# A change to a kernel

A Trainium2 kernel in Tile for eight cores. Each change is traced through the code before it is run; then its result is given, and at the end why.

## The inputs

From the reference program:

~~~python
D_MODEL = 1024
BATCH = 1
SEQ = 1024
DEPTH = 2
HEAD_DIM = 64
A_HEADS = 4
A_WIDTH = A_HEADS * HEAD_DIM
DILATED_PATTERNS = ((128, 1), (512, 4), (2048, 16))
ALIBI_MAX_EXP = 8.0
B_HEADS = 6
B_Q_RANK = 256
B_KV_RANK = 128
B_NOPE = 64
B_ROPE = 32
B_V = 64
B_QK = B_NOPE + B_ROPE
B_WIDTH = B_HEADS * B_V
C_HEADS = 6
C_KV_HEADS = 2
C_WIDTH = C_HEADS * HEAD_DIM
C_KV_WIDTH = C_KV_HEADS * HEAD_DIM
MIX_WIDTH = A_WIDTH + B_WIDTH + C_WIDTH
GRID_W = 64
ROPE_THETA = 10000.0
Q_BLOCK = 128
NORM_EPS = 1e-6
MASK_VALUE = -1e30
IN_SPLITS = (A_WIDTH, A_WIDTH, A_WIDTH, A_WIDTH,
             B_Q_RANK, B_KV_RANK, B_ROPE, B_WIDTH,
             C_WIDTH, C_KV_WIDTH, C_KV_WIDTH, C_WIDTH)
IN_COLS = sum(IN_SPLITS)
kernel_name = 'hybrid_dilated_mla_axial_gqa_encoder'
_drawn_inputs = setup_float32
def setup_float32(seed: int = 0) -> dict:
    key = jax.random.key(0)
    ks = jax.random.split(key, 16)
    def nrm(k, shape, scale):
        return jax.random.normal(k, shape, jnp.float32) * scale
    def gain(k, shape):
        return 1.0 + 0.02 * jax.random.normal(k, shape, jnp.float32)
    return {
        'x': jax.random.normal(ks[0], (BATCH, SEQ, D_MODEL), jnp.float32),
        'norm_g': gain(ks[1], (DEPTH, D_MODEL)),
        'w_in': nrm(ks[2], (DEPTH, D_MODEL, IN_COLS), D_MODEL ** -0.5),
        'a_q_norm_g': gain(ks[3], (DEPTH, HEAD_DIM)),
        'a_k_norm_g': gain(ks[4], (DEPTH, HEAD_DIM)),
        'b_q_lat_norm_g': gain(ks[5], (DEPTH, B_Q_RANK)),
        'b_kv_lat_norm_g': gain(ks[6], (DEPTH, B_KV_RANK)),
        'w_b_q_up': nrm(ks[7], (DEPTH, B_Q_RANK, B_HEADS * B_QK), B_Q_RANK ** -0.5),
        'w_b_kv_up': nrm(ks[8], (DEPTH, B_KV_RANK, B_HEADS * (B_NOPE + B_V)), B_KV_RANK ** -0.5),
        'b_q_norm_g': gain(ks[9], (DEPTH, B_QK)),
        'b_k_norm_g': gain(ks[10], (DEPTH, B_QK)),
        'c_q_norm_g': gain(ks[11], (DEPTH, HEAD_DIM)),
        'c_k_norm_g': gain(ks[12], (DEPTH, HEAD_DIM)),
        'w_out': nrm(ks[13], (DEPTH, MIX_WIDTH, D_MODEL), MIX_WIDTH ** -0.5),
    }
def setup_float32(seed=0):
    import zlib
    import numpy as np
    out = dict(_drawn_inputs(seed))
    spreads = {}
    factors = {'norm_g': 8.0,
     'a_q_norm_g': 8.0,
     'a_k_norm_g': 8.0,
     'b_q_lat_norm_g': 8.0,
     'b_kv_lat_norm_g': 8.0,
     'b_q_norm_g': 8.0,
     'b_k_norm_g': 8.0,
     'c_q_norm_g': 8.0,
     'c_k_norm_g': 8.0}
    for name, (base, spread) in spreads.items():
        noise = np.random.default_rng([zlib.crc32(name.encode()), seed]).standard_normal(out[name].shape)
        drawn = base * np.exp(spread * noise) if base else spread * noise
        out[name] = jnp.asarray(drawn.astype(out[name].dtype))
    for name, factor in factors.items():
        out[name] = (out[name] * factor).astype(out[name].dtype)
    return out
def setup_inputs():
    return {k: jnp.asarray(v).astype(jnp.bfloat16) for k, v in setup_float32(0).items()}
~~~

## The kernel

This version passes the check below. Parts that the changes do not touch are left out, as marked.

~~~python
import numpy as np
import concourse.bass as bass
import concourse.tile as tile
from concourse import mybir
F32 = mybir.dt.float32
F16 = mybir.dt.float16
BF16 = mybir.dt.bfloat16
ACT = mybir.ActivationFunctionType
ALU = mybir.AluOpType
AX = mybir.AxisListType
GROUPS = [list(range(8))]
EPS = 1e-6
MANUAL = (mybir.EngineType.PE, mybir.EngineType.Activation, mybir.EngineType.DVE, mybir.EngineType.Pool)
PLAN = {
    0: """
        KC KC KC KC KC KC QC KC QC KC QC KB KC QB QC QC QC H0 QA KB QC KB QB QC QA QC KB KB QB SC2 QA KB MC2 QA KB QA SC3 MC3 QA QB KA QB KA KB QB ZC2
        KA YC2 KB KB KB KA KB QB QB TC3 KB KA KB XC3 KA TC2 SC1 tC3 MC1 SC0 KA KB KB xC3 QB XC2 KA QB MC0 KB KA KB QA SC5 QB MC5 tC2 QB ZC0 QB YC0 b1
        QA xC2 GC VC3 SC4 QB GC TC1 GA QA MC4 QB QB GC tC1 GC QB QA b3 GB GA FC3 ZC4 VC2 XC1 xC1 TC0 b0 YC4 QB KB GA KB QB TC4 b2 GA QB XC0 GB SA1 VC1
        QB tC0 XC4 QB tC4 QB MA1 FC2 xC0 QB SB3 xC4 tC5 MB3 SB2 TC5 MB2 XC5 SA0 VC0 ZB2 xC5 MA0 FC0 SB1 YB2 TB3 EA1 tB3 GB FC1 VC5 VC4 MB1 FC5 SB0 XB3
        MB0 TA1 TB2 SB5 FC4 xB3 VB3 XA1 GB tB2 ZB0 EA0 MB5 VA1 SB4 XB2 YB0 MB4 p567 xB2 q567 TB0 XB0 SA2 TB1 ZB4 YB4 MA2 tB1 FB3 EA2 XB1 VB2 SA3 TA2
        tB0 H xB1 FA1 MA3 XA2 TB5 VB1 FB2 TA0 xB0 FB1 VB0 o567 VA2 XA0 FB0 tB5 EA3 VA0 XB5 TA3 XA3 xB5 FA2 TB4 tB4 XB4 FA0 VA3 p23 xB4 FA3 VB5 VB4 FB4
        q23 p01 FB5 q01 o23 p4 q4 o01 o4
# ... lines 23 to 32 left out
NEG = -30000.0
def input_shard_spec():
    return {"x": (None, ("core_a", "core_b", "hbm"), None)}
# ... lines 36 to 39 left out
    def f(d):
        d = np.abs(d)
        cnt = (d <= 64) * 1.0 + ((d % 4 == 0) & (d <= 256)) + (d % 16 == 0)
        with np.errstate(divide="ignore"):
            m = np.where(cnt > 0, np.log(np.maximum(cnt, 1)), NEG)
        return m, -d.astype(np.float64)
# ... lines 46 to 50 left out
    def cs(pos):
        a = (pos.astype(np.float32)[:, None] * fr.astype(np.float32)[None, :]).astype(np.float64)
        c, s = np.cos(a), np.sin(a)
        return np.concatenate([c, c], 1), np.concatenate([-s, s], 1)
    cb, sb = cs(tt)
    cr, sr = cs(tt // 64)
    cc, sc = cs(tt % 64)
    rope = np.concatenate([cb, sb, cr, cc, sr, sc], 1).astype(np.float32)
    return bt, ids, rope
def kernel(tc, ins, outs):
# ... lines 61 to 68 left out
    with ExitStack() as es:
# ... lines 70 to 72 left out
        sp = es.enter_context(tc.sbuf_pool(name="work", bufs=2))
        pp = es.enter_context(tc.psum_pool(name="ps", bufs=1))
        def tmp(*shape):
            n = int(np.prod(shape))
            t = sp.tile([128, 576], F32, name="tmp", tag="tmp", bufs=4)
            v = t[:, 0:n]
            if len(shape) == 2:
                v = v.rearrange("p (a b) -> p a b", a=shape[0])
            return v
        def bank(tag, bufs, dt):
            return pp.tile([128, 512] if dt == F32 else [128, 1024], dt, name="ps" + tag, tag=tag, bufs=bufs)
        def psS(dt=F32):
            return bank("S", 3, dt)
        def psT(dt=F32):
            return bank("T", 2, dt)
        turn = [0]
        def psX(dt=F16):
            return bank("X", 1, dt)
        def psO(dt=F32):
            return bank("O", 2, dt)
        def psP():
            turn[0] += 1
            return psX() if turn[0] % 3 == 0 else psO(F16)
        wz = cp.tile([128, 512], BF16, name="wz", tag="xx2")
# ... lines 97 to 99 left out
        for _ in range(13):
            nc.tensor.matmul(wu[:], lhsT=wz[:, 0:128], rhs=wz[:], start=True, stop=True)
        dstA = kp.tile([128, 8 * (512 + 260)], F16, name="dstA")
        dstA2 = kp.tile([128, 8 * 512], F16, name="dstA2")
        dstC = kp.tile([128, 8 * (256 + 130)], F16, name="dstC")
        dstC2 = kp.tile([128, 8 * 256], F16, name="dstC2")
        dstBh = kp.tile([128, 8 * 1024], F16, name="dstBh")
        dstBl = kp.tile([128, 8 * 768], F16, name="dstBl")
        dstBv = kp.tile([128, 8 * 390], F16, name="dstBv")
        nc.vector.memset(dstA2[64:128], 0.0)
        nc.scalar.copy(out=dstC2[64:128].rearrange("p (a b) -> p a b", a=4), in_=wz[64:128].unsqueeze(1).to_broadcast([64, 4, 512]))
        def after(later, earlier):
            tc.add_manual_dep(later.ins, earlier if isinstance(earlier, str) else earlier.ins.name,
                              mybir.DependencyInfo(mybir.DependencyClass.Sync, mybir.DependencyReason.DATA), reason="order")
        def collective(n, outs_):
            return tc.collective(replica_groups=GROUPS, shared_outs=outs_, sems=n)
        dsts = [t[:] for t in (dstC, dstC2, dstA, dstA2, dstBh, dstBl, dstBv)]
        entry0 = ExitStack()
        cc0 = entry0.enter_context(collective(3, dsts))
        ready0 = list(cc0.barrier_signals)[0].name
        nc.scalar.preload_act_table_set("natural_log_exp_and_others")
        xbf = cp.tile([128, 1024], BF16, name="xbf", tag="xx")
        nc.sync.dma_start(out=xbf[:], in_=ins["x"][0])
        ng = {}
        def load_ng(l, eng):
            ng[l] = cp.tile([128, 1024], BF16, name=f"ng{l}", tag="ng")
            eng.dma_start(out=ng[l][:], in_=ins["norm_g"][l:l + 1, :].to_broadcast([128, 1024]))
        load_ng(0, nc.sync)
        ids = cp.tile([128, 128], F16, name="ids")
        nc.scalar.dma_start(out=ids[:], in_=ids_d[:])
        ident = ids[:]
        identb = cp.tile([128, 128], BF16, name="identb")
        gains = {}
        def load_gain(n, w, eng):
            t = cp.tile([128, 2, w], BF16, name="g_" + n)
            d = eng.dma_start(out=t[:], in_=ins[n][:, :].unsqueeze(0).to_broadcast([128, 2, w]))
            if n in ("a_q_norm_g", "b_q_lat_norm_g"):
                seq(d, ready0)
            gains[n] = t
        RNG = {"KC": (2208, 2464), "B": (1024, 1440), "KA": (256, 768), "QC": (1824, 2208), "QA": (0, 256),
               "GC": (2464, 2848), "GA": (768, 1024), "GB": (1440, 1824)}
        GOFF = {"GC": 0, "GA": 384, "GB": 640}
        gtile = {}
        def load_w(l, names, dep=None):
            r = {}
            win = ins["w_in"][l].rearrange("(k p) c -> p k c", p=128)
            def dma(o, i):
                d = nc.sync.dma_start(out=o, in_=i)
                if dep is not None:
                    after(d, dep)
            for n in names:
                if n == "kvup":
                    t = wp.tile([128, 768], BF16, name="w_kvup")
                    dma(t[:], ins["w_b_kv_up"][l])
                elif n == "qup":
                    t = wp.tile([128, 2, 576], BF16, name="w_qup")
                    dma(t[:], ins["w_b_q_up"][l].rearrange("(k p) c -> p k c", p=128))
                elif n == "out":
                    t = wp.tile([128, 8, 1024], BF16, name="w_o", tag="G16")
                    dma(t[:], ins["w_out"][l].rearrange("(k p) c -> p k c", p=128))
                elif n in GOFF:
                    a, b = RNG[n]
                    if l not in gtile:
                        gtile[l] = wp.tile([128, 8, 1024], BF16, name="w_G", tag="G16")[:]
                    t = gtile[l][:, :, GOFF[n]:GOFF[n] + b - a]
                    dma(t, win[:, :, a:b])
                else:
                    a, b = RNG[n]
                    t = wp.tile([128, 8, b - a], BF16, name="w_" + n)
# ... lines 169 to 173 left out
        def seq(later, earlier):
            tc.add_manual_dep(later.ins, earlier if isinstance(earlier, str) else earlier.ins.name,
                              mybir.DependencyInfo(mybir.DependencyClass.NoSync, mybir.DependencyReason.DATA), reason="order")
        W0 = load_w(0, ["KC"])
        pid = nc.sync.partition_id()
        rope = cp.tile([128, 192], F32, name="rope")
        nc.sync.dma_start(out=rope[:], in_=rope_d[bass.ds(pid * 128, 128), :])
        W0.update(load_w(0, ["QC", "B"]))
        for n, w in (("c_k_norm_g", 64), ("c_q_norm_g", 64), ("b_kv_lat_norm_g", 128), ("b_k_norm_g", 96), ("b_q_norm_g", 96),
                     ("a_k_norm_g", 64), ("a_q_norm_g", 64), ("b_q_lat_norm_g", 256)):
            load_gain(n, w, nc.scalar if n[0] == "c" else nc.gpsimd)
        bt = cp.tile([128, 4, 8, 128], F32, name="bt")
        def bc(ap, shape):
            return ap.to_broadcast(shape)
        tabs = {}
        def make_tabs(l, dep=None, order=None, parts="CBA"):
            def gtt(**kw):
                i = nc.gpsimd.tensor_tensor(**kw)
                if dep is not None:
                    after(i, dep)
                if order is not None:
                    seq(i, order)
            for qk in "kq" if "C" in parts else "":
                cg = cp.tile([128, 64], F32, name=f"cgC{qk}{l}", tag=f"cgC{qk}")
                sg = cp.tile([128, 64], F32, name=f"sgC{qk}{l}", tag=f"sgC{qk}")
                g = gains[f"c_{qk}_norm_g"][:, l, :]
                gtt(out=cg[:], in0=rope[:, 64:128], in1=g, op=ALU.mult)
                gv = g.rearrange("p (a b c) -> p a b c", a=2, b=2)
                sv = sg[:].rearrange("p (a b c) -> p a b c", a=2, b=2)
                rv = rope[:, 128:192].rearrange("p (a b c) -> p a b c", a=2, b=2)
                for b in range(2):
                    gtt(out=sv[:, :, b, :], in0=rv[:, :, b, :], in1=gv[:, :, 1 - b, :], op=ALU.mult)
                tabs["C", qk, l] = (cg, sg)
            for qk in "kq" if "B" in parts else "":
                cgb = cp.tile([128, 96], F32, name=f"cgB{qk}{l}", tag=f"cgB{qk}")
                sgb = cp.tile([128, 32], F32, name=f"sgB{qk}{l}", tag=f"sgB{qk}")
                g = gains[f"b_{qk}_norm_g"][:, l, :]
                if qk == "q":
                    gtt(out=cgb[:, 0:64], in0=gains["b_k_norm_g"][:, l, 0:64], in1=g[:, 0:64], op=ALU.mult)
                gtt(out=cgb[:, 64:96], in0=rope[:, 0:32], in1=g[:, 64:96], op=ALU.mult)
                for b in range(2):
                    gtt(out=sgb[:, 16 * b:16 * b + 16], in0=rope[:, 32 + 16 * b:48 + 16 * b],
                        in1=g[:, 80 - 16 * b:96 - 16 * b], op=ALU.mult)
                tabs["B", qk, l] = (cgb, sgb)
            if "A" in parts:
                ga = cp.tile([128, 64], F32, name=f"gA{l}", tag="gA")
                gtt(out=ga[:], in0=gains["a_k_norm_g"][:, l, :], in1=gains["a_q_norm_g"][:, l, :], op=ALU.mult)
                tabs["A", "q", l] = ga
        QT = {n: cp.tile([128, h, 128], F16, name="T" + n) for n, h in
              (("1C", 6), ("2C", 6), ("1A", 4), ("2A", 4), ("1B", 6), ("2B", 6), ("3B", 6))}
        nc.gpsimd.memset(QT["2C"][64:128], 0.0)
        nc.gpsimd.memset(QT["2A"][64:128], 0.0)
        zA = cp.tile([128, 64 + 16], F16, name="zA")
        zB = cp.tile([128, 96 + 16], F16, name="zB")
        nc.vector.memset(zA[:], 0.0)
        nc.vector.memset(zB[:], 0.0)
        epst = {}
        for m in (1, 64, 96):
            epst[m] = cp.tile([128, 1], F32, name=f"eps{m}")
            nc.vector.memset(epst[m][:], m * EPS)
        def rstd(ss, n, eps):
            r = sp.tile([128, n], F32, name=f"rstd{n}", bufs=4)
            nc.scalar.activation(out=r[:], in_=ss, func=ACT.Ln, bias=eps)
            nc.scalar.activation(out=r[:], in_=r[:], func=ACT.Exp, scale=-0.5)
            return r
        def const_col(shape, cols, val, name):
            t = cp.tile(shape, F16, name=name)
            nc.vector.memset(cols(t), val)
            return t
        last = lambda t: t[:, :, t.shape[2] - 1:]
        srcV = {k: const_col([128, n * 193], lambda t: t[:, n * 128:].rearrange("p (h d) -> p h d", h=n)[:, :, 64:65], 1.0, "src1" + k)
                for k, n in (("C", 2), ("A", 4))}
        VBt = const_col([128, 6, 65], last, 1.0, "VB")
        tokL = {("C", True): const_col([128, 2, 65], last, 1.0, "kLC"), ("A", True): const_col([128, 4, 65], last, 1.0, "kLA"),
                ("B", True): const_col([128, 6, 97], last, 1.0, "kLB"), ("C", False): const_col([128, 6, 65], last, 0.0, "qLC"),
                ("A", False): const_col([128, 4, 65], last, 0.0, "qLA"), ("B", False): const_col([128, 6, 97], last, 0.0, "qLB")}
        sent = {}
        def send(cc, n, dst, more=False):
            p = sent.setdefault((id(cc), n), [0, []])
            for d, m in dst:
                p[0] += cc.remote_dma_broadcast_einops(d, m, remote_sem=cc.sems[n], repeat="R p f -> S p R f")
                p[1].append(d)
            if not more:
                cc.wait_inc(cc.sems[n], p[0], acquire=p[1])
                del sent[id(cc), n]
            return cc.last_trigger
        def flat(t):
            return t.rearrange("p a b -> p (a b)")
        def plus_eps(b, ss):
            nc.vector.tensor_scalar(out=b, in0=ss, scalar1=1.0 / 1024, scalar2=EPS, op0=ALU.mult, op1=ALU.add)
        def sumsq(x, ss):
            nc.scalar.activation(out=tmp(512), in_=x[:, 0:512], func=ACT.Square, accum_out=ss[:, 0:1])
            nc.vector.tensor_tensor_reduce(out=tmp(512), in0=x[:, 512:1024], in1=x[:, 512:1024], scale=1.0, scalar=0.0,
                                           op0=ALU.mult, op1=ALU.add, accum_out=ss[:, 2:3])
            plus_eps(ss[:, 1:2], ss[:, 2:3])
        def layer(l, x_in, ssx, W, cc, emit_x, hooks):
            hl = l == 0
            rx = sp.tile([128, 1], F32, name="rx", bufs=1)
            nc.scalar.activation(out=rx[:], in_=ssx[:, 0:1], func=ACT.Ln, scale=1.0 / 1024, bias=ssx[:, 1:2])
            nc.scalar.activation(out=rx[:], in_=rx[:], func=ACT.Exp, scale=-0.5)
            hi = sp.tile([128, 1024], F16, name="hhi", tag="hy", bufs=1)
            gx = ng[l]
            hT = sp.tile([128, 8, 128], F16, name="hT", bufs=1)
            if hl:
                lo = sp.tile([128, 1024], F16, name="hlo", tag="P", bufs=3)
                lT = sp.tile([128, 8, 128], F16, name="lT", tag="lTy", bufs=1)
            for j in range(4):
                c = slice(256 * j, 256 * j + 256)
                if hl:
                    hf = tmp(256)
                    nc.vector.scalar_tensor_tensor(out=hf, in0=x_in[:, c], scalar=rx[:], in1=gx[:, c], op0=ALU.mult, op1=ALU.mult)
                    nc.scalar.copy(out=hi[:, c], in_=hf)
                    nc.vector.tensor_sub(lo[:, c], hf, hi[:, c])
                else:
                    nc.vector.scalar_tensor_tensor(out=hi[:, c], in0=x_in[:, c], scalar=rx[:], in1=gx[:, c], op0=ALU.mult, op1=ALU.mult)
                for src, dst in ((hi, hT), (lo, lT)) if hl else ((hi, hT),):
                    ps = psP()
                    for k in range(2):
                        nc.tensor.transpose(ps[:, 128 * k:128 * k + 128], src[:, 256 * j + 128 * k:256 * j + 128 * k + 128], ident)
                    d = flat(dst[:, 2 * j:2 * j + 2, :])
                    if src is hi:
                        first_hT = nc.scalar.copy(out=d, in_=ps[:, 0:256])
                    else:
                        nc.vector.tensor_copy(out=d, in_=ps[:, 0:256])
# ... lines 298 to 300 left out
        def body(l, x_in, W, cc, emit_x, hooks, hT, lT):
            hl = l == 0
            def proj(ps, w, n, lon):
                for k in range(8):
                    nc.tensor.matmul(ps[:, 0:n], lhsT=hT[:, k, :], rhs=w[:, k, 0:n], start=k == 0, stop=k == 7 and not (hl and lon))
                if hl and lon:
                    for k in range(8):
                        nc.tensor.matmul(ps[:, 0:lon], lhsT=lT[:, k, :], rhs=w[:, k, 0:lon], start=False, stop=k == 7)
            def square(p3, nh, d, scale):
                sq = tmp(nh, d)
                nc.scalar.activation(out=sq, in_=p3, func=ACT.Square, scale=scale)
                return sq
            def rowsum(sq, nh):
                ss = sp.tile([128, nh], F32, name=f"ss{nh}", bufs=4)
                nc.vector.tensor_reduce(out=ss[:], in_=sq, axis=AX.X, op=ALU.add)
                return ss
            def rbc(r, h0, nh, d):
                return r[:, h0:h0 + nh].unsqueeze(2).to_broadcast([128, nh, d])
            def hbc(t, nh):
                return t.unsqueeze(1).to_broadcast([128, nh, t.shape[1]])
            def swap_halves(eng, o, x, sg, nh, blocks):
                for b in range(2):
                    if blocks == 1:
                        o0, i0 = 16 * b, 16 * (1 - b)
                        eng.tensor_tensor(out=o[:, :, o0:o0 + 16], in0=x[:, :, i0:i0 + 16], in1=hbc(sg[:, o0:o0 + 16], nh), op=ALU.mult)
                    else:
                        ov = o.rearrange("p h (a b c) -> p h a b c", a=2, b=2)[:, :, :, b, :]
                        xv = x.rearrange("p h (a b c) -> p h a b c", a=2, b=2)[:, :, :, 1 - b, :]
                        gv = sg[:].rearrange("p (a b c) -> p a b c", a=2, b=2)[:, :, b, :]
                        eng.tensor_tensor(out=ov, in0=xv, in1=gv.unsqueeze(1).to_broadcast([128, nh, 2, 16]), op=ALU.mult)
            def transposes(ps, src3, nh, rows):
                for h in range(nh):
                    nc.tensor.transpose(ps[0:rows, 128 * h:128 * h + 128], src3[:, h], ident)
            R = {}
            order = "CAB"
            def keys64(kind, nk, wname, vcol, dst, dst2):
                ps = psS()
                proj(ps, W[wname], 128 * nk, 64 * nk)
                yield
                s1 = srcV[kind]
                V = s1[:, nk * 128:].rearrange("p (h d) -> p h d", h=nk)
                k3 = ps[:, 0:64 * nk].rearrange("p (h d) -> p h d", h=nk)
                sq = square(k3, nk, 64, 0.125)
                nc.scalar.copy(out=V[:, :, 0:64], in_=ps[:, vcol:vcol + 64 * nk].rearrange("p (h d) -> p h d", h=nk))
                yield
                ss = rowsum(sq, nk)
                yield
                r = rstd(ss[:], nk, epst[1][:])
                yield
                L = tokL[kind, True]
                if kind == "C" or hl:
                    kr = tmp(nk, 64)
                    nc.vector.tensor_tensor(out=kr, in0=k3, in1=rbc(r, 0, nk, 64), op=ALU.mult)
                    if kind == "C":
                        t2 = tmp(nk, 64)
                        cg, sg = tabs["C", "k", l]
                        swap_halves(nc.vector, t2, kr, sg, nk, 2)
                        nc.vector.tensor_tensor(out=kr, in0=kr, in1=hbc(cg[:], nk), op=ALU.mult)
                        nc.vector.tensor_add(kr if hl else L[:, :, 0:64], kr, t2)
                else:
                    nc.vector.tensor_tensor(out=L[:, :, 0:64], in0=k3, in1=rbc(r, 0, nk, 64), op=ALU.mult)
                yield
                if hl:
                    H = sp.tile([128, nk, 2, 64], F16, name=f"{kind}H", tag=f"tokH{nk}", bufs=1)
                    nc.scalar.copy(out=H[:], in_=kr.unsqueeze(2).to_broadcast([128, nk, 2, 64]))
                    yield
                    nc.vector.tensor_sub(L[:, :, 0:64], kr, H[:, :, 0, :])
                    yield
                s2 = sp.tile([65, nk * 128], F16, name=f"src2{kind}", bufs=1)
                pl = psO(F16)
                transposes(pl, L, nk, 65)
                if hl:
                    transposes(pl[:, 512:], H[:].rearrange("p h a b -> p h (a b)"), nk, 128)
                yield
                d2 = dst2[:, 0:8 * nk * 128].rearrange("p (r f) -> p r f", r=8)
                nc.vector.tensor_copy(out=s2[:], in_=pl[0:65, 0:nk * 128])
                if hl:
                    nc.scalar.copy(out=s1[:, 0:nk * 128], in_=pl[:, 512:512 + nk * 128])
                    d1 = dst[:, 0:8 * nk * 193].rearrange("p (r f) -> p r f", r=8)
                    t = send(cc, order.index(kind), [(d1, s1[:]), (d2[0:65], s2[:])])
                    R["k" + kind] = d1, d2, d1[:, :, nk * 128:]
                else:
                    d1 = dst[:, 0:8 * nk * 65].rearrange("p (r f) -> p r f", r=8)
                    t = send(cc, order.index(kind), [(d1, s1[:, nk * 128:]), (d2[0:65], s2[:])])
                    R["k" + kind] = None, d2, d1
                if kind == "C":
                    hooks[0](t)
                yield
            def latent(x, r, g, n):
                nk = n // 128
                hi_ = sp.tile([128, n], F16, name="lath", tag=f"lath{n}", bufs=1)
                parts = [hi_]
                if hl:
                    lf = tmp(n)
                    nc.vector.scalar_tensor_tensor(out=lf, in0=x, scalar=r[:], in1=g, op0=ALU.mult, op1=ALU.mult)
                    yield
                    nc.scalar.copy(out=hi_[:], in_=lf)
                    yield
                    lo_ = sp.tile([128, n], F16, name="latl", tag=f"latl{n}", bufs=1)
                    nc.vector.tensor_sub(lo_[:], lf, hi_[:])
                    parts.append(lo_)
                else:
                    nc.vector.scalar_tensor_tensor(out=hi_[:], in0=x, scalar=r[:], in1=g, op0=ALU.mult, op1=ALU.mult)
                yield
                px = psX()
                for i, p in enumerate(parts):
                    for k in range(nk):
                        c = (i * nk + k) * 128
                        nc.tensor.transpose(px[:, c:c + 128], p[:, 128 * k:128 * k + 128], ident)
                yield
                T = sp.tile([128, len(parts) * nk, 128], F16, name="latT", tag=f"latT{n}", bufs=1)
                nc.vector.tensor_copy(out=flat(T[:]), in_=px[:, 0:len(parts) * nk * 128])
                R["lat%d" % n] = [[T[:, i * nk + k, :] for k in range(nk)] for i in range(len(parts))]
                yield
            def split96(k, L):
                H = sp.tile([128, 6, 96], F16, name="tokBH", bufs=1)
                R["H96"] = H
                nc.scalar.copy(out=H[:], in_=k)
                yield
                nc.gpsimd.tensor_sub(L[:, :, 0:96], k, H[:])
                yield
            def keysB():
# ... lines 423 to 425 left out
                sse = sp.tile([128, 2], F32, name="sse")
# ... lines 427 to 429 left out
                pe = sp.tile([128, 1, 32], F32, name="pe", bufs=1)
                nc.scalar.copy(out=pe[:, 0, :], in_=ps[:, 128:160])
                yield
                epe = sp.tile([128, 1], F32, name="epe")
                nc.gpsimd.tensor_scalar(out=epe[:], in0=sse[:, 1:2], scalar1=EPS, scalar2=None, op0=ALU.add)
                cg, sg = tabs["B", "k", l]
                per = sp.tile([128, 1, 32], F32, name="per", bufs=1)
# ... lines 437 to 463 left out
                L = tokL["B", True]
                kb = sp.tile([128, 6, 96], F32, name="kb", tag="tmpq", bufs=1)[:] if hl else L
                for hh in range(2):
                    h3 = slice(3 * hh, 3 * hh + 3)
                    nc.vector.tensor_tensor(out=kb[:, h3, 0:64], in0=pus[hh][:, :, 0:64], in1=rbc(r, 3 * hh, 3, 64), op=ALU.mult)
                nc.gpsimd.tensor_tensor(out=kb[:, :, 64:96], in0=per[:].to_broadcast([128, 6, 32]), in1=rbc(r, 0, 6, 32), op=ALU.mult)
                yield
                if hl:
                    yield from split96(kb, L)
                sl = sp.tile([97, 768], F16, name="srcBl", bufs=1)
                dl = dstBl[0:97].rearrange("p (r f) -> p r f", r=8)
                dh = None
                if hl:
                    sh = sp.tile([96, 768], F16, name="srcBh", bufs=1)
                    px = psX()
                    transposes(px, R["H96"], 6, 96)
                    yield
                    nc.scalar.copy(out=sh[:], in_=px[0:96, 0:768])
                    dh = dstBh[0:96, 0:6144].rearrange("p (r f) -> p r f", r=8)
                    send(cc, 2, [(dh, sh[:])], more=True)
                    yield
                px = psX()
                transposes(px, L, 6, 97)
                yield
                nc.vector.tensor_copy(out=sl[:], in_=px[0:97, 0:768])
                t = send(cc, 2, [(dl, sl[:])])
                R["kB"] = dh, dl, dv
                hooks[2](t)
                yield
            def queries64(kind, nh, wname):
# ... lines 494 to 497 left out
                if kind == "A":
                    qr = sp.tile([128, nh, 64], F32, name="qrA", bufs=1)[:]
                    nc.scalar.copy(out=qr, in_=q3)
                    q3 = qr
                    yield
                sq = square(q3, nh, 64, 1.0)
                yield
                ss = rowsum(sq, nh)
                yield
                r = rstd(ss[:], nh, epst[64][:])
                yield
                L = tokL[kind, False]
                if kind == "C":
                    qr = tmp(nh, 64)
                fin = qr if hl else L[:, :, 0:64]
                nc.vector.tensor_tensor(out=qr, in0=q3, in1=rbc(r, 0, nh, 64), op=ALU.mult)
                if kind == "C":
                    t2 = tmp(nh, 64)
                    cg, sg = tabs["C", "q", l]
                    swap_halves(nc.vector, t2, qr, sg, nh, 2)
                    nc.vector.tensor_tensor(out=qr, in0=qr, in1=hbc(cg[:], nh), op=ALU.mult)
                    nc.vector.tensor_add(fin, qr, t2)
                else:
                    nc.vector.tensor_tensor(out=fin, in0=qr, in1=hbc(tabs["A", "q", l][:], nh), op=ALU.mult)
                yield
                if hl:
                    H = sp.tile([128, nh, 2, 64], F16, name=f"{kind}H", tag=f"tokH{nh}", bufs=1)
                    nc.scalar.copy(out=H[:, :, 0, :], in_=qr)
                    yield
                    (nc.vector if kind == "C" else nc.gpsimd).tensor_sub(H[:, :, 1, :], qr, H[:, :, 0, :])
                    yield
                T1, T2 = QT["1" + kind], QT["2" + kind]
                if hl:
                    px = psO(F16) if kind == "C" else psX()
                    transposes(px, H[:].rearrange("p h a b -> p h (a b)"), nh, 128)
                    yield
                    nc.scalar.copy(out=flat(T1[:]), in_=px[:, 0:nh * 128])
                    nc.gpsimd.tensor_copy(out=flat(T2[0:64]), in_=flat(T1[0:64]))
                else:
                    px = psO(F16) if kind == "C" else psX()
                    transposes(px, L, nh, 65)
                    yield
                    nc.scalar.copy(out=flat(T2[0:65]), in_=px[0:65, 0:nh * 128])
                R["q" + kind] = T1, T2
                yield
            def queriesB():
                ps = psS()
                proj(ps, W["QB"], 256, 256)
                yield
                lq = flat(sp.tile([128, 6, 96], F32, name="lq", tag="tmpq", bufs=1)[:])[:, 0:256]
                nc.scalar.copy(out=lq, in_=ps[:, 0:256])
                yield
                ss = sp.tile([128, 1], F32, name="ssq")
                nc.scalar.activation(out=junk[:, 0:256], in_=lq, func=ACT.Square, scale=1.0 / 16, accum_out=ss[:])
                r = rstd(ss[:], 1, epst[1][:])
                yield
                yield from latent(lq, r, gains["b_q_lat_norm_g"][:, l, :], 256)
                qT = R["lat256"]
                q = sp.tile([128, 6, 96], F32, name="qb", tag="tmpq", bufs=1)[:]
                for j in range(2):
                    pu = psS()
                    ops = [(qT[i][k], k) for i in range(len(qT)) for k in range(2)]
                    for n, (a, k) in enumerate(ops):
                        nc.tensor.matmul(pu[:, 0:288], lhsT=a, rhs=W["qup"][:, k, 288 * j:288 * j + 288], start=n == 0, stop=n == len(ops) - 1)
                    yield
                    nc.scalar.copy(out=q[:, 3 * j:3 * j + 3, :], in_=pu[:, 0:288].rearrange("p (h d) -> p h d", h=3))
                    yield
                sq = square(q, 6, 96, 1.0)
                yield
                ss = rowsum(sq, 6)
                yield
                r = rstd(ss[:], 6, epst[96][:])
                yield
                nc.vector.tensor_tensor(out=q, in0=q, in1=rbc(r, 0, 6, 96), op=ALU.mult)
                yield
                cg, sg = tabs["B", "q", l]
                t2 = tmp(6, 32)
                L = tokL["B", False]
                fin = q if hl else L
                swap_halves(nc.gpsimd, t2, q[:, :, 64:96], sg, 6, 1)
                nc.gpsimd.tensor_tensor(out=q[:, :, 64:96], in0=q[:, :, 64:96], in1=hbc(cg[:, 64:96], 6), op=ALU.mult)
                nc.gpsimd.tensor_tensor(out=fin[:, :, 64:96], in0=q[:, :, 64:96], in1=t2, op=ALU.add)
                yield
                nc.vector.tensor_tensor(out=fin[:, :, 0:64], in0=q[:, :, 0:64], in1=hbc(cg[:, 0:64], 6), op=ALU.mult)
                yield
                if hl:
                    yield from split96(q, L)
                T1, T2, T3 = QT["1B"], QT["2B"], QT["3B"]
                px = psX()
                if hl:
                    transposes(px, R["H96"], 6, 96)
                    yield
                    nc.scalar.copy(out=flat(T1[0:96]), in_=px[0:96, 0:768])
                    nc.gpsimd.tensor_copy(out=flat(T2[0:96]), in_=flat(T1[0:96]))
                    yield
                    px = psX()
                    transposes(px, L[:, :, 0:96], 6, 96)
                    yield
                    nc.scalar.copy(out=flat(T3[0:96]), in_=px[0:96, 0:768])
                else:
                    transposes(px, L, 6, 97)
                    yield
                    nc.scalar.copy(out=flat(T2[0:97]), in_=px[0:97, 0:768])
                R["qB"] = T1[0:96], T2[0:97], T3[0:96]
                yield
            def gate(kind, n):
# ... lines 604 to 606 left out
                z = sp.tile([128, 384], F32, name="gz", bufs=1)[:, 0:n]
# ... lines 608 to 614 left out
                sg = sp.tile([128, n], F16, name=f"sg{kind}", bufs=1)
                nc.gpsimd.tensor_tensor(out=sg[:], in0=e, in1=z, op=ALU.mult)
                R["g" + kind] = sg
                yield
            gens = {"KC": keys64("C", 2, "KC", 128, dstC, dstC2), "KB": keysB(), "KA": keys64("A", 4, "KA", 256, dstA, dstA2),
                    "QC": queries64("C", 6, "QC"), "QA": queries64("A", 4, "QA"), "QB": queriesB(),
                    "GC": gate("C", 384), "GA": gate("A", 256), "GB": gate("B", 384)}
            y = sp.tile([128, 1024], F16, name="y", tag="hy", bufs=1)
            YC = {"C": 640, "A": 0, "B": 256}
            sb, us, mn, PA, PT, pt, po, pz = {}, {}, {}, {}, {}, {}, {}, {}
            def S(u):
                kind, h = u
                T = R["q" + kind]
                K1, K2, V = R["k" + kind]
                kh = h // 3 if kind == "C" else h
                prs = [(T[1], K2)] + ([(T[0], K1)] if hl else []) if kind == "A" else [(T[0], K1) if hl else (T[1], K2)]
                sb[u] = psS(), psS()
                for j in range(2):
                    for n, (a, b) in enumerate(prs):
                        nc.tensor.matmul(sb[u][j][:], lhsT=a[:, h, :], rhs=b[:, 4 * j:4 * j + 4, 128 * kh:128 * kh + 128], start=n == 0, stop=n == len(prs) - 1)
            def M(u):
                kind, h = u
                m2 = sp.tile([128, 2], F32, name="mx2", bufs=3)
                if kind == "A":
                    us[h] = tmp(512), tmp(512)
                for j in range(2):
                    if kind == "A":
                        nc.vector.tensor_tensor_reduce(out=us[h][j], in0=sb[u][j][:], in1=flat(bt[:, h, 4 * j:4 * j + 4]), scale=-1.0,
                                                       scalar=3.0e38, op0=ALU.add, op1=ALU.min, accum_out=m2[:, j:j + 1])
                    else:
                        nc.vector.tensor_reduce(out=m2[:, j:j + 1], in_=sb[u][j][:], axis=AX.X, op=ALU.max, negate=True)
                if kind == "A":
                    mn[h] = sp.tile([128, 1], F32, name="mA", bufs=3)
                    o = mn[h][:]
                else:
                    zt, zo = (zB, 96) if kind == "B" else (zA, 64)
                    o = zt[:, zo + h:zo + h + 1]
                nc.vector.tensor_tensor(out=o, in0=m2[:, 0:1], in1=m2[:, 1:2], op=ALU.min)
            def E(u):
                h = u[1]
                PA[h] = sp.tile([128, 1024], F16, name="PA", tag="PA", bufs=2)
                for j in range(2):
                    nc.scalar.activation(out=PA[h][:, 512 * j:512 * j + 512], in_=us[h][j], func=ACT.Exp, scale=-1.0, bias=mn[h][:])
            def Z(u):
                kind, a = u
                zt, zo = (zB, 96) if kind == "B" else (zA, 64)
                pz[u] = psX()
                for i in range(2):
                    nc.tensor.transpose(pz[u][0:zo + 1, 128 * i:128 * i + 128], zt[:, a + i:a + i + zo + 1], ident)
            def Y(u):
                kind, a = u
                zo = 96 if kind == "B" else 64
                nc.scalar.copy(out=flat(R["q" + kind][1][zo:zo + 1, a:a + 2, :]), in_=pz[u][zo:zo + 1, 0:256])
            def T(u, j=0):
                kind, h = u
                if kind == "A":
                    pt[u] = psX()
                    for kt in range(8):
                        nc.tensor.transpose(pt[u][:, 128 * kt:128 * kt + 128], PA[h][:, 128 * kt:128 * kt + 128], ident)
                    return
                qT = R["q" + kind]
                K1, K2, V = R["k" + kind]
                kh = h // 3 if kind == "C" else h
                cs = slice(128 * kh, 128 * kh + 128)
                pt[u, j] = psT()
                for k in range(4):
# ... lines 681 to 689 left out
            def X(u, j=0):
                kind, h = u
                if j == 0:
                    PT[u] = sp.tile([128, 1024], F16, name="P", tag="P", bufs=3)
                if kind == "A":
                    (nc.vector.tensor_copy if h % 2 else nc.scalar.copy)(out=PT[u][:], in_=pt[u][:])
                else:
                    nc.scalar.activation(out=PT[u][:, 512 * j:512 * j + 512], in_=pt[u, j][:], func=ACT.Exp)
            def V(u):
                kind, h = u
                po[u] = psO()
                kh = h // 3 if kind == "C" else h
                vals = R["k" + kind][2]
                for kt in range(8):
                    nc.tensor.matmul(po[u][:, 0:65], lhsT=PT[u][:, 128 * kt:128 * kt + 128],
                                     rhs=vals[:, kt, 65 * kh:65 * kh + 65], start=kt == 0, stop=kt == 7)
            def F(u):
                kind, h = u
                p = po[u][:, 0:65]
                rec = sp.tile([128, 1], F32, name="rec1", bufs=3)
                nc.vector.reciprocal(out=rec[:], in_=p[:, 64:65])
                c = YC[kind] + 64 * h
                nc.vector.scalar_tensor_tensor(out=y[:, c:c + 64], in0=p[:, 0:64], scalar=rec[:],
                                               in1=R["g" + kind][:, 64 * h:64 * h + 64], op0=ALU.mult, op1=ALU.mult)
            yTs, pso, py = [], [], {}
            def yt(ks):
                py[ks] = psX()
                for i, k in enumerate(ks):
                    nc.tensor.transpose(py[ks][:, 128 * i:128 * i + 128], y[:, 128 * k:128 * k + 128], ident)
            def yc(ks):
                if not yTs:
                    yTs.append(sp.tile([128, 8, 128], F16, name="yT", tag="lTy", bufs=1))
                nc.scalar.copy(out=flat(yTs[0][:, ks[0]:ks[0] + len(ks), :]), in_=py[ks][:, 0:128 * len(ks)])
            def O(ks):
                start = not pso
                if start:
                    pso.extend([psS(), psS()])
                for j in range(2):
                    c = slice(512 * j, 512 * j + 512)
                    if start and hl:
                        nc.tensor.matmul(pso[j][:], lhsT=identb[:], rhs=x_in[:, c], start=True, stop=False)
                    for n, k in enumerate(ks):
                        nc.tensor.matmul(pso[j][:], lhsT=yTs[0][:, k, :], rhs=W["out"][:, k, c], start=start and not hl and n == 0, stop=k == 4)
# ... lines 733 to 752 left out
        ss0 = cp.tile([128, 3], F32, name="ss0")
        sumsq(xbf, ss0)
        x1 = cp.tile([128, 1024], F32, name="x1")
        ss1 = cp.tile([128, 3], F32, name="ss1")
        def emit_x1(pso, xin):
            for j in (0, 1):
                k = (2, 0)[j]
                nc.scalar.activation(out=junk[:], in_=pso[j][:], func=ACT.Square, accum_out=ss1[:, k:k + 1])
                nc.vector.tensor_copy(out=x1[:, 512 * j:512 * j + 512], in_=pso[j][:])
                if j == 0:
                    plus_eps(ss1[:, 1:2], ss1[:, 2:3])
            warm = psO()
            for _ in range(7):
                nc.tensor.matmul(warm[:], lhsT=identb[:], rhs=xin[:, 0:512], start=True, stop=True)
        x2 = cp.tile([128, 1024], BF16, name="x2", tag="xx")
        def emit_x2(pso, xin):
            for j in range(2):
                nc.vector.tensor_add(x2[:, 512 * j:512 * j + 512], pso[j][:], xin[:, 512 * j:512 * j + 512])
# ... lines 771 to 773 left out
        def hookC(t):
            W0.update(load_w(0, ["KA", "qup", "GC", "GA", "GB"], t))
            for src in (m2_d, dd_d):
                parts.append(sp.tile([128, 1024], F16, name="btp", tag="PA", bufs=2))
                after(nc.sync.dma_start(out=parts[-1][:].rearrange("p (a b) -> p a b", a=8), in_=src[:, bass.ds(7 - pid, 8), :]), t)
        parts = []
        def bias(h):
            nc.vector.scalar_tensor_tensor(out=flat(bt[:, h]), in0=parts[1][:], scalar=2.0 ** (-2 * (h + 1)), in1=parts[0][:], op0=ALU.mult, op1=ALU.add)
        def hookB(t):
            hold.append(t)
        hold = []
        def hookM():
            W0.update(load_w(0, ["out"], hold[0]))
            W1.update(load_w(1, ["KC", "QC", "B", "kvup", "KA", "QA", "qup"], hold[0]))
            load_ng(1, nc.sync)
            make_tabs(1)
            nc.vector.tensor_copy(out=identb[:], in_=ident)
# ... lines 791 to 804 left out
~~~

## The check

Each version is built for the chip and then run in the instruction-level simulator with its race detector on. The run must end, and the outputs must be finite and agree with the reference within bounds. A version can fail by a data race, a semaphore race, a deadlock, NaN or inf, wrong values, a read of memory that it has not written, or a refusal by the build. The simulator fills memory that was never written with NaN and refuses most reads of bytes that still belong to an earlier tile. Tile gives a tile its slot at its first write; tiles of one tag take their slots in the order in which the code first writes them, while other ready work may be reordered; a deadlock over slots is found when the kernel is built. The race detector takes semaphore waits and drains, with what follows from them, as order. Queue order serves between TensorE's matmuls and transposes, except in the row-tile case below; on another engine it does not order a compute instruction's write after an earlier compute instruction's read, whatever the distance. It also counts as data races, when nothing orders them, two engines on one PSUM bank and 32-partition quadrant, reads included; two matmuls from different row tiles of one tiling mode into one bank and quadrant; and two Pool instructions in which different Q7 cores both read or both write the same 16 partitions, the cores being counted from each operand's start partition. A wait on an engine's compute instruction covers its earlier compute instructions. Most reads of SBUF or PSUM bytes last written under another tensor's name are refused, padding included.

## Change 1, to the kernel above

~~~diff
--- before.py
+++ after.py
@@ -106,7 +106,6 @@
         dstBh = kp.tile([128, 8 * 1024], F16, name="dstBh")
         dstBl = kp.tile([128, 8 * 768], F16, name="dstBl")
         dstBv = kp.tile([128, 8 * 390], F16, name="dstBv")
-        nc.vector.memset(dstA2[64:128], 0.0)
         nc.scalar.copy(out=dstC2[64:128].rearrange("p (a b) -> p a b", a=4), in_=wz[64:128].unsqueeze(1).to_broadcast([64, 4, 512]))
         def after(later, earlier):
             tc.add_manual_dep(later.ins, earlier if isinstance(earlier, str) else earlier.ins.name,
@@ -222,7 +221,6 @@
         QT = {n: cp.tile([128, h, 128], F16, name="T" + n) for n, h in
               (("1C", 6), ("2C", 6), ("1A", 4), ("2A", 4), ("1B", 6), ("2B", 6), ("3B", 6))}
         nc.gpsimd.memset(QT["2C"][64:128], 0.0)
-        nc.gpsimd.memset(QT["2A"][64:128], 0.0)
         zA = cp.tile([128, 64 + 16], F16, name="zA")
         zB = cp.tile([128, 96 + 16], F16, name="zB")
         nc.vector.memset(zA[:], 0.0)
@@ -244,9 +242,9 @@
         srcV = {k: const_col([128, n * 193], lambda t: t[:, n * 128:].rearrange("p (h d) -> p h d", h=n)[:, :, 64:65], 1.0, "src1" + k)
                 for k, n in (("C", 2), ("A", 4))}
         VBt = const_col([128, 6, 65], last, 1.0, "VB")
-        tokL = {("C", True): const_col([128, 2, 65], last, 1.0, "kLC"), ("A", True): const_col([128, 4, 65], last, 1.0, "kLA"),
+        tokL = {("C", True): const_col([128, 2, 65], last, 1.0, "kLC"),
                 ("B", True): const_col([128, 6, 97], last, 1.0, "kLB"), ("C", False): const_col([128, 6, 65], last, 0.0, "qLC"),
-                ("A", False): const_col([128, 4, 65], last, 0.0, "qLA"), ("B", False): const_col([128, 6, 97], last, 0.0, "qLB")}
+                ("B", False): const_col([128, 6, 97], last, 0.0, "qLB")}
         sent = {}
         def send(cc, n, dst, more=False):
             p = sent.setdefault((id(cc), n), [0, []])
@@ -347,7 +345,7 @@
                 yield
                 r = rstd(ss[:], nk, epst[1][:])
                 yield
-                L = tokL[kind, True]
+                L = tokL[kind, True] if kind == "C" else sp.tile([128, nk, 2, 64], F16, name="ALk", bufs=1)
                 if kind == "C" or hl:
                     kr = tmp(nk, 64)
                     nc.vector.tensor_tensor(out=kr, in0=k3, in1=rbc(r, 0, nk, 64), op=ALU.mult)
@@ -358,30 +356,35 @@
                         nc.vector.tensor_tensor(out=kr, in0=kr, in1=hbc(cg[:], nk), op=ALU.mult)
                         nc.vector.tensor_add(kr if hl else L[:, :, 0:64], kr, t2)
                 else:
-                    nc.vector.tensor_tensor(out=L[:, :, 0:64], in0=k3, in1=rbc(r, 0, nk, 64), op=ALU.mult)
+                    nc.vector.tensor_tensor(out=L[:], in0=k3.unsqueeze(2).to_broadcast([128, nk, 2, 64]),
+                                            in1=r[:].unsqueeze(2).unsqueeze(2).to_broadcast([128, nk, 2, 64]), op=ALU.mult)
                 yield
                 if hl:
                     H = sp.tile([128, nk, 2, 64], F16, name=f"{kind}H", tag=f"tokH{nk}", bufs=1)
                     nc.scalar.copy(out=H[:], in_=kr.unsqueeze(2).to_broadcast([128, nk, 2, 64]))
                     yield
-                    nc.vector.tensor_sub(L[:, :, 0:64], kr, H[:, :, 0, :])
-                    yield
-                s2 = sp.tile([65, nk * 128], F16, name=f"src2{kind}", bufs=1)
+                    if kind == "C":
+                        nc.vector.tensor_sub(L[:, :, 0:64], kr, H[:, :, 0, :])
+                    else:
+                        nc.vector.tensor_sub(L[:], kr.unsqueeze(2).to_broadcast([128, nk, 2, 64]), H[:])
+                    yield
+                rows = 65 if kind == "C" else 128
+                s2 = sp.tile([rows, nk * 128], F16, name=f"src2{kind}", bufs=1)
                 pl = psO(F16)
-                transposes(pl, L, nk, 65)
+                transposes(pl, L if kind == "C" else L[:].rearrange("p h a b -> p h (a b)"), nk, rows)
                 if hl:
                     transposes(pl[:, 512:], H[:].rearrange("p h a b -> p h (a b)"), nk, 128)
                 yield
                 d2 = dst2[:, 0:8 * nk * 128].rearrange("p (r f) -> p r f", r=8)
-                nc.vector.tensor_copy(out=s2[:], in_=pl[0:65, 0:nk * 128])
+                nc.vector.tensor_copy(out=s2[:], in_=pl[0:rows, 0:nk * 128])
                 if hl:
                     nc.scalar.copy(out=s1[:, 0:nk * 128], in_=pl[:, 512:512 + nk * 128])
                     d1 = dst[:, 0:8 * nk * 193].rearrange("p (r f) -> p r f", r=8)
-                    t = send(cc, order.index(kind), [(d1, s1[:]), (d2[0:65], s2[:])])
+                    t = send(cc, order.index(kind), [(d1, s1[:]), (d2[0:rows], s2[:])])
                     R["k" + kind] = d1, d2, d1[:, :, nk * 128:]
                 else:
                     d1 = dst[:, 0:8 * nk * 65].rearrange("p (r f) -> p r f", r=8)
-                    t = send(cc, order.index(kind), [(d1, s1[:, nk * 128:]), (d2[0:65], s2[:])])
+                    t = send(cc, order.index(kind), [(d1, s1[:, nk * 128:]), (d2[0:rows], s2[:])])
                     R["k" + kind] = None, d2, d1
                 if kind == "C":
                     hooks[0](t)
@@ -506,10 +509,12 @@
                 yield
                 r = rstd(ss[:], nh, epst[64][:])
                 yield
-                L = tokL[kind, False]
                 if kind == "C":
                     qr = tmp(nh, 64)
-                fin = qr if hl else L[:, :, 0:64]
+                    L = tokL["C", False]
+                elif not hl:
+                    L = sp.tile([128, nh, 2, 64], F16, name="ALq", bufs=1)
+                fin = L[:, :, 0:64] if kind == "C" and not hl else qr
                 nc.vector.tensor_tensor(out=qr, in0=q3, in1=rbc(r, 0, nh, 64), op=ALU.mult)
                 if kind == "C":
                     t2 = tmp(nh, 64)
@@ -518,13 +523,19 @@
                     nc.vector.tensor_tensor(out=qr, in0=qr, in1=hbc(cg[:], nh), op=ALU.mult)
                     nc.vector.tensor_add(fin, qr, t2)
                 else:
-                    nc.vector.tensor_tensor(out=fin, in0=qr, in1=hbc(tabs["A", "q", l][:], nh), op=ALU.mult)
+                    g = tabs["A", "q", l][:]
+                    if hl:
+                        nc.vector.tensor_tensor(out=qr, in0=qr, in1=hbc(g, nh), op=ALU.mult)
+                    else:
+                        nc.vector.tensor_tensor(out=L[:], in0=qr.unsqueeze(2).to_broadcast([128, nh, 2, 64]),
+                                                in1=g.unsqueeze(1).unsqueeze(1).to_broadcast([128, nh, 2, 64]), op=ALU.mult)
                 yield
                 if hl:
                     H = sp.tile([128, nh, 2, 64], F16, name=f"{kind}H", tag=f"tokH{nh}", bufs=1)
-                    nc.scalar.copy(out=H[:, :, 0, :], in_=qr)
-                    yield
-                    (nc.vector if kind == "C" else nc.gpsimd).tensor_sub(H[:, :, 1, :], qr, H[:, :, 0, :])
+                    i = 1 if kind == "C" else 0
+                    nc.scalar.copy(out=H[:, :, i, :], in_=qr)
+                    yield
+                    (nc.vector if kind == "C" else nc.gpsimd).tensor_sub(H[:, :, 1 - i, :], qr, H[:, :, i, :])
                     yield
                 T1, T2 = QT["1" + kind], QT["2" + kind]
                 if hl:
@@ -532,12 +543,15 @@
                     transposes(px, H[:].rearrange("p h a b -> p h (a b)"), nh, 128)
                     yield
                     nc.scalar.copy(out=flat(T1[:]), in_=px[:, 0:nh * 128])
-                    nc.gpsimd.tensor_copy(out=flat(T2[0:64]), in_=flat(T1[0:64]))
+                    nc.gpsimd.tensor_copy(out=flat(T2[0:64]), in_=flat(T1[64 * i:64 * i + 64]))
+                    if kind == "A":
+                        nc.gpsimd.tensor_copy(out=flat(T2[64:128]), in_=flat(T1[0:64]))
                 else:
                     px = psO(F16) if kind == "C" else psX()
-                    transposes(px, L, nh, 65)
-                    yield
-                    nc.scalar.copy(out=flat(T2[0:65]), in_=px[0:65, 0:nh * 128])
+                    rows = 65 if kind == "C" else 128
+                    transposes(px, L if kind == "C" else L[:].rearrange("p h a b -> p h (a b)"), nh, rows)
+                    yield
+                    nc.scalar.copy(out=flat(T2[0:rows]), in_=px[0:rows, 0:nh * 128])
                 R["q" + kind] = T1, T2
                 yield
             def queriesB():
@@ -627,11 +641,18 @@
                 T = R["q" + kind]
                 K1, K2, V = R["k" + kind]
                 kh = h // 3 if kind == "C" else h
-                prs = [(T[1], K2)] + ([(T[0], K1)] if hl else []) if kind == "A" else [(T[0], K1) if hl else (T[1], K2)]
                 sb[u] = psS(), psS()
-                for j in range(2):
-                    for n, (a, b) in enumerate(prs):
-                        nc.tensor.matmul(sb[u][j][:], lhsT=a[:, h, :], rhs=b[:, 4 * j:4 * j + 4, 128 * kh:128 * kh + 128], start=n == 0, stop=n == len(prs) - 1)
+                hs = [slice(0, 64), slice(64, 128)]
+                if kind == "A":
+                    prs = ([(T[0], K1)] if hl else []) + [([T[1][s] for s in hs], [K2[s] for s in hs])]
+                elif kind == "C" and hl:
+                    prs = [([T[1][hs[0]], T[0][hs[1]]], [K1[s] for s in hs])]
+                else:
+                    prs = [(T[0], K1) if hl else (T[1], K2)]
+                for n, (a, b) in enumerate(prs):
+                    for j in range(2):
+                        aj, bj = (a[j], b[j]) if isinstance(a, list) else (a, b)
+                        nc.tensor.matmul(sb[u][j][:], lhsT=aj[:, h, :], rhs=bj[:, 4 * j:4 * j + 4, 128 * kh:128 * kh + 128], start=n == 0, stop=n == len(prs) - 1)
             def M(u):
                 kind, h = u
                 m2 = sp.tile([128, 2], F32, name="mx2", bufs=3)
~~~

### Trace

1. Hunks in the diff's order.
   - Two memsets of rows 64:128 go: `dstA2` (vector) and `QT["2A"]` (Pool).
   - `tokL` loses `kLA` and `qLA`.
   - `keys64`: for A, `L` becomes an `sp` tile `ALk` [128,4,2,64]. The layer-1 product and the layer-0 subtraction write it doubled. `rows` is 128 for A and 65 for C, in `s2`, the transposes, the copy and the send.
   - `queries64`: A uses `ALq` in layer 1 only. `fin` is rewritten. In layer 0, C stores hi at index 1 and lo at index 0. T2 is filled by Pool copies from T1.
   - `S`: scores use row slices 0:64 and 64:128, one per `j`, and the loops over `n` and `j` are exchanged.

2. Who writes `dstA2[64:128]` now? `rows` = 128 for A, so `s2` is [128,512], written by `pl[0:rows, 0:nk*128]`. The send targets `d2[0:rows]`, with `d2` = `dst2[:, 0:4096]` viewed as 8×512. The tile is 8·512 wide, so all 128 partitions and all columns are sent in both layers. The send count comes from `p[0] +=` the call's own return, and `acquire=p[1]` holds the same `d2[0:rows]`. `dstA` is likewise filled only by sends. Closed by `(d2[0:rows], s2[:])`.

3. Who writes `QT["2A"][64:128]`? In layer 0 two Pool copies fill it: `T2[0:64]` from `T1[64*i:64*i+64]` with i = 0, and `T2[64:128]` from `T1[0:64]`. In layer 1 `flat(T2[0:rows])` with rows = 128 covers it. For C in layer 0, `T2[0:64]` comes from `T1[64:128]`; rows 64:128 keep the surviving memset, and Y writes row 64. No read precedes a write.

4. Are the shifted Pool copies legal and free of core conflicts? They move 64 partitions, 64 to 0 for C and 0 to 64 for A. The operands are F16 in SBUF, so no PSUM is touched. The check counts cores from each operand's start, so shifted operands have a place in its model. The A copies read T1 0:64 with cores 0 to 3 both times and write disjoint halves of T2. The C copy reads T1 rows 64:127 with cores 0 to 3. The C memset wrote 64:128, while the copy writes 0:64. The source T1 is a ScalarE write, which Tile orders by semaphore. Among these copies and the memset nothing conflicts.

5. Is `L` defined and shaped on every path? Keys, A, layer 0: `tensor_sub(L[:], kr → [128,4,2,64], H[:])`, with H of the same shape. Keys, A, layer 1: `k3` [128,4,64] gains a broadcast axis, and `r[:]` [128,4] becomes [128,4,1,1] and broadcasts. That is partition plus three free dims, as `swap_halves` has in its [128,nh,2,16] form. Only `k3` is in PSUM, so the one-PSUM-input limit of the Trainium skill's "PSUM — Partial Sum Buffer" holds. Queries, A, layer 0 leave `L` unbound, but that branch reads H only. Queries, A, layer 1 bind `ALq` and write it whole from `qr` and `g`. For C, `fin` is `qr` or `L[:, :, 0:64]`, as before.

6. Could the two new tiles contend? A default tag taken from the variable would put `ALk` and `ALq` under one slot. But `gains` and `const_col` make many live tiles from one variable `t` with only `name` differing, so the names separate them. Each has one use per layer, or one in all. `ALk` of layer 1 waits for layer 0's transposes, long issued. The two are 1024 bytes each against the two removed 520-byte tiles: about 1 KiB of growth.

7. Do the transposes fit? For A, `L[:].rearrange("p h a b -> p h (a b)")` gives 128-wide heads; four take columns 0:512 of the F16 bank. H's four start at `pl[:, 512:]` and end at 1024. In layer 1, `px` takes 512 columns. C's keys keep `L` at 65 rows and 256 columns.

8. Are A's scores still right in layer 0? T1 holds qhi in rows 0:64 and qlo in 64:128. K1 holds khi twice, so `(T[0], K1)` gives qhi·khi + qlo·khi. The second pair is T2[s]·K2[s]: either half holds qhi and klo, so j = 0 and j = 1 both add qhi·klo once. The former product had row 64 as 0 times 1 and zeros above, so the sum is equal. In layer 1 the single pair gives q·k per half.

9. Do the accumulation flags survive the loop exchange? For A, layer 0, the order is (n0,j0), (n0,j1), (n1,j0), (n1,j1). Each `sb[u][j]` has its own bank. `start` is true at n = 0, which clears that bank only, and n = 1 adds there. For one-pair units start and stop are both true. `first_mm` in bank j1 does not touch bank j0, by the same skill page's zero region.

10. Do different row tiles meet in one bank? j = 0 runs at rows 0:64 into `sb[u][0]`, and j = 1 at rows 64:128 into `sb[u][1]`: two banks. Both operands of each matmul start at the same partition, which "TensorE: Matmul & The Clock Gate" requires. In A, layer 0, a full 128-row matmul precedes the 64-row one in the same bank; that is another tiling mode, while the check names different row tiles of one mode.
    Across units the three S banks rotate, so a bank written at rows 64:128 for one unit can later be written at rows 0:64. M's vector read stands between them: the read waits for the old matmul, and the slot release makes the new one wait for the read. The tile release closes this.

11. C, layer 0, S: j = 0 takes `T[1][0:64]`, which is qhi, with K1[0:64]; j = 1 takes `T[0][64:128]`, also qhi since hi sits at i = 1, with K1[64:128]. qlo·khi is dropped. Does the output feel that? S for C feeds only M's `negate=True` max, which Z and Y put into row 64 of T2 as F16. Any per-row shift cancels in F's division by column 64. With gains near 8, q has norm about 8 and k about 64, so a score reaches about 512 and the dropped part is at most about 0.25; exp grows by a small factor, safe in F16. That the max was already without qhi·klo agrees.

12. Does the swap of hi and lo harm the T stage for C? T's matmul lines are left out. K1's halves are identical khi, so the 128-row product is unchanged by the swap, and T2[0:64] remains qhi.

13. Does S reading T2 for C race with Y writing it? S reads rows 0:64, the Pool copy's rows; Y writes row 64 only. The copy is traced before `R["qC"]` is set, so Tile makes the matmul wait for it.

14. Weighing: no step reached a fault. The riskiest access is the pair of row-tiled matmuls with reused S banks, closed by `sb[u][j]` giving each half its own bank and by M's reads between reuses. Next come the partition-shifted Pool copies. The left-out lines of `T` and `queries64` leave a remainder of doubt. The forecast is that the version passes.

Verdict before the run: it passes the check (chance of passing: 82 in 100).

### Result

The version passed the check.

## Why change 1 passed

A near version deadlocked:

~~~text
concourse.bass_interp.DeadlockException: Deadlock detected!
Tile AL_1993 (needed by I-1995, InstTensorTensor from kernel.py::530) is waiting for a slot of tag 'AL' (without tag= or offset=, a tile's tag is its name) of pool 'work' (bufs=1); all of that tag's slots are held by AL_1982.
If the tiles on a line above must be live at the same time, raise bufs= for their tag or give some of them another tag.
Core 0, ins I-2010, InstTensorCopy from kernel.py::415 deadlocked waiting for instruction I-1995, InstTensorTensor from kernel.py::530 to start in instruction I-2010
[cut]
~~~

From that version to this one:

~~~diff
--- before.py
+++ after.py
@@ -346,5 +346,5 @@
                 r = rstd(ss[:], nk, epst[1][:])
                 yield
-                L = tokL[kind, True] if kind == "C" else sp.tile([128, nk, 2, 64], F16, name="AL", bufs=1)
+                L = tokL[kind, True] if kind == "C" else sp.tile([128, nk, 2, 64], F16, name="ALk", bufs=1)
                 if kind == "C" or hl:
                     kr = tmp(nk, 64)
@@ -514,5 +514,5 @@
                     L = tokL["C", False]
                 elif not hl:
-                    L = sp.tile([128, nh, 2, 64], F16, name="AL", bufs=1)
+                    L = sp.tile([128, nh, 2, 64], F16, name="ALq", bufs=1)
                 fin = L[:, :, 0:64] if kind == "C" and not hl else qr
                 nc.vector.tensor_tensor(out=qr, in0=q3, in1=rbc(r, 0, nh, 64), op=ALU.mult)
~~~

The easiest place to break was slot sharing. In layer 1 the A keys write a doubled `L` and the A queries write another, each [128, 4, 2, 64] in F16 with `bufs=1`. What keeps them apart is the pair `name="ALk", bufs=1` and `name="ALq", bufs=1`.

The near version named both `AL`. Its message states the rule: without `tag=` or `offset=`, a tile's tag is its name. So two tiles had one slot: `AL_1993`, needed by I-1995, waited while `AL_1982` held it. Counting from the hunk header, the blamed `kernel.py::530` is the queries' `nc.vector.tensor_tensor(out=L[:], in0=qr.unsqueeze(2)`; the holder is likely the layer-1 keys' tile. That slot frees only after the keys' transposes. The message prints I-2010, an `InstTensorCopy`, stuck behind I-1995; by the same counting it is likely `latent`'s copy of `px`. How the wait leads back to the keys' transposes is cut off, so the full cycle is likely, not shown.

With two names, neither write waits for the other tile. The earlier kernel had `kLA` and `qLA` as separate tiles, so it had no such wait.

The trace in hindsight. Step 6 decided it: the names separate the two slots, which the message's tag rule confirms; the step inferred this from `gains` and `const_col`. One step is false as worded: step 13, "reads rows 0:64", holds only in layer 0. In layer 1, C takes `(T[1], K2)` with `a[:, h, :]`, all 128 rows, row 64 included; that read precedes the maximum that Y later writes there. Recounted and right: 1024 and 520 bytes, 512 columns, a score near 512 and a dropped part near 0.25. Step 12 rested on T's left-out lines; the pass settles that doubt for this check, along with the row-tiled banks of step 10 and the shifted Pool copies of step 4. Nothing was run on a chip.

To carry over. When persistent tiles are replaced by pool tiles with `bufs=1`, check whether two that can be live at once share a tag, which without `tag=` is the tile's name.
